# A change to a kernel

A Trainium2 kernel in raw Bass. Each change is traced through the code before it is run; then its result is given, and at the end why.

## The inputs

From the reference program:

~~~python
D_MODEL = 1024
BATCH = 1
SEQ = 1024
DEPTH = 2
N_META = 16
BLOCK = 128
PAD_FRONT = BLOCK - N_META
HEAD_DIM = 64
SB_HEADS = 4
DIFF_HEADS = 4
CONV_GROUPS = 8
SB_W = SB_HEADS * HEAD_DIM
DIFF_W = DIFF_HEADS * HEAD_DIM
CONV_W = CONV_GROUPS * HEAD_DIM
MIX_W = SB_W + DIFF_W + CONV_W
IN_COLS = 3 * SB_W + 3 * DIFF_W + 3 * CONV_W
DIFF_SUB = HEAD_DIM // 2
ROPE_DIM = DIFF_SUB // 4
ROPE_THETA = 500000.0
CONV_K = 3
N_EXPERTS = 16
N_GROUPS = 4
EXPERTS_PER_GROUP = N_EXPERTS // N_GROUPS
TOP_K = 2
D_FF_EXPERT = 128
ALPHA = (2.0 * DEPTH) ** 0.25
BETA_INIT = (8.0 * DEPTH) ** -0.25
LN_EPS = 1e-5
NEG_BIG = -1e30
kernel_name = "hybrid_sb_diff_conv_grouped_moe"
_drawn_inputs = setup_inputs
def setup_inputs(seed: int = 0) -> dict:
    key = jax.random.key(seed)
    ks = jax.random.split(key, 20)
    nrm = jax.random.normal
    f32 = jnp.float32
    return {
        "x": nrm(ks[0], (BATCH, SEQ, D_MODEL), f32),
        "meta_tokens": nrm(ks[1], (N_META, D_MODEL), f32),
        "w_in": nrm(ks[2], (DEPTH, D_MODEL, IN_COLS), f32) * D_MODEL ** -0.5,
        "conv_w": nrm(ks[3], (DEPTH, CONV_K, CONV_W), f32) * CONV_K ** -0.5,
        "lambda_q1": nrm(ks[4], (DEPTH, DIFF_SUB), f32) * 0.1,
        "lambda_k1": nrm(ks[5], (DEPTH, DIFF_SUB), f32) * 0.1,
        "lambda_q2": nrm(ks[6], (DEPTH, DIFF_SUB), f32) * 0.1,
        "lambda_k2": nrm(ks[7], (DEPTH, DIFF_SUB), f32) * 0.1,
        "diff_norm_g": 1.0 + 0.02 * nrm(ks[8], (DEPTH, HEAD_DIM), f32),
        "w_out": nrm(ks[9], (DEPTH, MIX_W, D_MODEL), f32) * MIX_W ** -0.5 * BETA_INIT,
        "ln1_g": 1.0 + 0.02 * nrm(ks[10], (DEPTH, D_MODEL), f32),
        "ln1_b": 0.02 * nrm(ks[11], (DEPTH, D_MODEL), f32),
        "router_w": nrm(ks[12], (D_MODEL, N_EXPERTS), f32) * D_MODEL ** -0.5,
        "router_bias": 0.01 * nrm(ks[13], (N_EXPERTS,), f32),
        "w_gate": nrm(ks[14], (DEPTH, N_EXPERTS, D_MODEL, D_FF_EXPERT), f32) * D_MODEL ** -0.5,
        "w_up": nrm(ks[15], (DEPTH, N_EXPERTS, D_MODEL, D_FF_EXPERT), f32) * D_MODEL ** -0.5,
        "w_down": nrm(ks[16], (DEPTH, N_EXPERTS, D_FF_EXPERT, D_MODEL), f32) * D_FF_EXPERT ** -0.5 * BETA_INIT,
        "ln2_g": 1.0 + 0.02 * nrm(ks[17], (DEPTH, D_MODEL), f32),
        "ln2_b": 0.02 * nrm(ks[18], (DEPTH, D_MODEL), f32),
    }
def setup_inputs(seed=0):
    import zlib
    import numpy as np
    out = dict(_drawn_inputs(seed))
    spreads = {}
    factors = {'lambda_q2': 7.088, 'diff_norm_g': 3.249}
    for name, (base, spread) in spreads.items():
        noise = np.random.default_rng([zlib.crc32(name.encode()), seed]).standard_normal(out[name].shape)
        drawn = base * np.exp(spread * noise) if base else spread * noise
        out[name] = __import__('jax').numpy.asarray(drawn.astype(out[name].dtype))
    for name, factor in factors.items():
        out[name] = (out[name] * factor).astype(out[name].dtype)
    return out
~~~

## The kernel

This version passes the check below. Parts that the changes do not touch are left out, as marked.

~~~python
import math
from contextlib import ExitStack
import numpy as np
import concourse.bass as bass
from concourse import mybir
F32 = mybir.dt.float32
F32R = mybir.dt.float32r
BF16 = mybir.dt.bfloat16
I32 = mybir.dt.int32
U32 = mybir.dt.uint32
ALU = mybir.AluOpType
ACT = mybir.ActivationFunctionType
AX = mybir.AxisListType.X
ds = bass.ds
P = 128
D = 1024
KD = D // P
SEQ = 1024
N_META = 16
# ... lines 20 to 22 left out
XT = SEQ // P
# ... lines 24 to 34 left out
N_EXP = 16
N_GRP = 4
FF = 128
BLOCKS = N_EXP + (2 * TOK - N_EXP) // P
# ... lines 39 to 45 left out
CONST_COLS = dict(ident=P, suffix=P, prefix=P, ones=P, rotate=P, negmask=P + 4, iota=P, tokid=TILES,
                  valid=TILES, prio16=16, prio4=4, thr=TILES, thr_blk=BLOCKS, half=1)
def const_slices():
    at, out = 0, {}
    for name, n in CONST_COLS.items():
        out[name] = slice(at, at + n)
        at += n
    return out, at
def shape_constants():
# ... lines 55 to 80 left out
    c[:, where["half"]] = -0.5
# ... lines 82 to 120 left out
class Map:
    def __init__(self, nc, at, end):
        self.nc, self.at, self.end = nc, at, end
    def put(self, name, shape, dt, size=4):
        n = size
        for s in shape[1:]:
            n *= s
        t = self.nc.alloc_sbuf_tensor_at(name, shape, dt, offset=self.at)
        self.at += (n + 31) // 32 * 32
        assert self.at <= self.end, (name, self.at, self.end)
        return t
def f32(ap):
    return ap.bitcast(F32)
def wait_apart(eng, sem, value, passed):
    eng.wait_ge(sem, value)
    eng.sem_inc(passed, 1)
# ... lines 137 to 147 left out
def build_trunk(nc, x, meta_tokens, w_in, conv_w, lambda_q1, lambda_k1, lambda_q2, lambda_k2,
                diff_norm_g, w_out, ln1_g, ln1_b, router_w, router_bias, w_gate, w_up, w_down,
                ln2_g, ln2_b, consts, rope, lam_consts, out):
    h_dram = nc.dram_tensor("h_rows", [ROWS, D], F32, kind="Internal").ap()
    h1_dram = nc.dram_tensor("h1_rows", [ROWS, D], F32, kind="Internal").ap()
    y_dram = nc.dram_tensor("y_slots", [BLOCKS * P, D], F32, kind="Internal").ap()
    ctx = ExitStack()
    with ctx:
# ... lines 156 to 165 left out
        router = m.put("router", [P, KD, N_EXP], F32)
        rbias = m.put("rbias", [P, N_EXP], F32)
        logits = m.put("logits", [P, TILES, N_EXP], F32)
# ... lines 169 to 177 left out
        m.at = (m.at + 63) // 64 * 64
        at0 = m.at
        act_hi = m.put("act_hi", [P, KD, ROWS], F32R)
        act_lo = m.put("act_lo", [P, KD, ROWS], F32R)
        under = m.at
        x_rows = Map(nc, under, end).put("x_rows", [P, TILES, D], F32)
# ... lines 184 to 186 left out
        after_qkv = a.at
        w_raw = [a.put(f"w_raw{b}", [P, KD, P], F32) for b in range(3)]
        w_hi = [a.put(f"w_hi{b}", [P, KD, P], F32R) for b in range(3)]
        w_lo = [a.put(f"w_lo{b}", [P, KD, P], F32R) for b in range(3)]
# ... lines 191 to 199 left out
        q_hi_at = b.at
# ... lines 201 to 208 left out
        after_k = t.at
# ... lines 210 to 223 left out
        t = Map(nc, q_hi_at, b.at)
        sq = t.put("sq", [P, TILES * 4, HD], F32)
        t = Map(nc, b.at, end)
# ... lines 227 to 229 left out
        wo_hi = c.put("wo_hi", [P, KD, D], F32R)
        wo_lo = c.put("wo_lo", [P, KD, D], F32R)
        after_wo = c.at
        wo_raw = [c.put(f"wo_raw{i}", [P, D], F32) for i in range(2)]
        ln_g = c.put("ln_g", [P, D], F32)
        ln_b = c.put("ln_b", [P, D], F32)
        res = [c.put(f"res{i}", [P, D], F32) for i in range(3)]
        nrm = [c.put(f"nrm{i}", [P, D], F32) for i in range(3)]
        h1_t = c.put("h1_t", [P, KD, P], F32)
        f = Map(nc, under, after_wo)
        y_a = [f.put(f"y_a{i}", [P, D], F32) for i in range(3)]
        y_b = [f.put(f"y_b{i}", [P, D], F32) for i in range(3)]
        d = Map(nc, at0, under)
        sel = d.put("sel", [P, TILES, N_EXP], F32)
        prb = d.put("prb", [P, TILES, N_EXP], F32)
        tmp = [d.put(f"tmp{i}", [P, TILES, BLOCKS], F32) for i in range(3)]
        pair = d.put("pair", [P, TILES * N_GRP, 6], F32)
        small = d.put("small", [P, 16, TILES, N_GRP], F32)
        onehot = [d.put(f"onehot{i}", [P, TILES, N_EXP], F32) for i in range(2)]
        member = d.put("member", [P, TILES, N_EXP], F32)
        before = d.put("before", [P, TILES + 1, N_EXP], F32)
        slots = d.put("slots", [P, TILES, N_EXP], F32)
        blk = d.put("blk", [P, 8, N_EXP], F32)
        cnt_ge = d.put("cnt_ge", [P, N_EXP, BLOCKS], F32)
# ... lines 254 to 264 stand in the diff
        xt_hi = [e.put(f"xt_hi{i}", [P, KD, P], F32R) for i in range(2)]
        xt_lo = [e.put(f"xt_lo{i}", [P, KD, P], F32R) for i in range(2)]
        hid = [e.put(f"hid{i}", [P, 3, FF], F32) for i in range(2)]
        hid_hi = [e.put(f"hid_hi{i}", [P, P], F32R) for i in range(2)]
        hid_lo = [e.put(f"hid_lo{i}", [P, P], F32R) for i in range(2)]
        ps = ctx.enter_context(nc.psum_tensor("ps", [P, 8, 512], F32))
        pre = {n: ctx.enter_context(nc.semaphore("pre_" + n)) for n in
               ("const", "vec", "trans", "hi", "lo", "h_saved", "y_filled", "pad")
# ... lines 273 to 280 left out
        with nc.Block() as block:
            @block.sync
            def _(sp_):
                sp_.dma_start(cst[:], consts).then_inc(pre["const"], 16)
                sp_.dma_start(router[:], router_w.rearrange("(k p) e -> p k e", p=P)).then_inc(pre["const"], 16)
                sp_.dma_start(rbias[:], router_bias.rearrange("(a e) -> a e", a=1).to_broadcast([P, N_EXP])) \
# ... lines 287 to 307 left out
            def _(dve):
# ... lines 309 to 314 left out
                for n in range(TILES):
                    for j in range(2):
                        dve.wait_ge(pre["hi"], 2 * n + j + 1)
                        dve.tensor_tensor(act_lo[:, 4 * j:4 * j + 4, n * P:(n + 1) * P],
                                          ps[:, 2 * (n % 4) + j, :].rearrange("p (k t) -> p k t", k=4),
                                          f32(act_hi[:, 4 * j:4 * j + 4, n * P:(n + 1) * P]),
                                          ALU.subtract).then_inc(pre["lo"], 1)
# ... lines 322 to 333 left out
        pool_passed, dve_passed, pe_passed = sem("pool_passed"), sem("dve_passed"), sem("pe_passed")
        with nc.Fori(0, DEPTH) as layer:
            L = ds(layer, 1)
# ... lines 337 to 340 left out
            with nc.Block() as block:
                @block.sync
                def _(sp_):
                    sp_.dma_start(taps[:], conv_w[L].rearrange("a p (j t) -> p (a j) t", t=3)).then_inc(taps_in, 16)
                    def load(tile, r, col):
                        sp_.wait_ge(w_lo_ready, tile + 1)
                        sp_.dma_start(w_raw[r][:], w_in[L, :, ds(col, P)].rearrange(
                            "a (k p) c -> p (a k) c", p=P)).then_inc(w_loaded[r], 16)
                    with sp_.Fori(0, QKV_TILES // 3) as i:
                        for r in range(3):
                            load(3 * i + r, r, (3 * i + r) * P)
                    with sp_.Fori(0, CONV_TILES) as j:
                        for r in range(3):
                            load(QKV_TILES + 3 * j + r, r, CONV0 + r * CONV_W + j * P)
                @block.gpsimd
                def _(pool):
                    pool.sem_inc(w_lo_ready, 3)
                    with pool.Fori(0, (QKV_TILES + 3 * CONV_TILES) // 3) as i:
                        for r in range(3):
                            tile = 3 * i + r
                            wait_apart(pool, acc_ready, 3 * tile + 3, pool_passed)
                            wait_apart(pool, w_loaded[r], 16 * (i + 1), pool_passed)
                            pool.tensor_copy(w_hi[r][:], w_raw[r][:]).then_inc(w_hi_ready, 1)
                            pool.wait_ge(w_hi_ready, tile + 1)
                            pool.tensor_tensor(w_lo[r][:], w_raw[r][:], f32(w_hi[r][:]), ALU.subtract) \
                                .then_inc(w_lo_ready, 1)
                @block.tensor
                def _(pe):
                    pe.sem_inc(acc_ready, 9)
                    with pe.Fori(0, (QKV_TILES + 3 * CONV_TILES) // 3) as i:
                        for r in range(3):
                            tile = 3 * i + r
                            pe.wait_ge(w_lo_ready, 3 + tile + 1)
                            for n, (c0, c1) in enumerate(CHUNKS):
                                pe.wait_ge(acc_taken[n], tile + 1)
                                for k in range(KD):
                                    last = three_passes(pe, ps[:, n, 0:c1 - c0], w_hi[r][:, k, :],
                                                        w_lo[r][:, k, :], act_hi[:, k, c0:c1],
                                                        act_lo[:, k, c0:c1], k == 0, k == KD - 1)
                                last.then_inc(acc_ready, 1)
                @block.scalar
                def _(act):
                    for n in range(3):
                        act.sem_inc(acc_taken[n], 1)
# ... lines 385 to 388 left out
                    with act.Fori(0, QKV_TILES // 3) as i:
                        for r in range(3):
                            for n, (c0, c1) in enumerate(CHUNKS):
                                take(3 * i + r, n, qkv[:, ds(3 * i + r, 1), c0:c1].rearrange("p a t -> p (a t)"))
                    with act.Fori(0, CONV_TILES) as j:
                        act.wait_ge(conv_done, j + 1)
                        for r, dst in enumerate((gate_b, gate_c)):
                            for n, (c0, c1) in enumerate(CHUNKS):
                                take(QKV_TILES + 3 * j + r, n, dst[:, c0:c1])
                @block.vector
                def _(dve):
                    dve.sem_inc(conv_done, 1)
# ... lines 401 to 403 left out
                    with dve.Fori(0, CONV_TILES) as j:
                        link = Link(dve, conv_link, 1 + 5 * j)
                        tile = QKV_TILES + 3 * j + 2
                        for n, (c0, c1) in enumerate(CHUNKS):
# ... lines 408 to 424 left out
                        dve.sem_inc(conv_done, 1)
# ... lines 426 to 434 left out
            DIAG = [n for n, s in enumerate(SB_STEPS) if s["diag"]]
            ENDS = [n for n, s in enumerate(SB_STEPS) if s["last"]]
# ... lines 437 to 439 left out
            with nc.Block() as block:
                @block.sync
                def _(sp_):
                    with sp_.If(layer < 1):
# ... lines 444 to 447 left out
                def _(pe):
                    for n in range(TILES):
                        rows = P if n < XT else N_META
                        if n >= 2:
                            pe.wait_ge(v_taken, n - 1)
                        for j in range(4):
                            tile = (SB_V, SB_V + 1, DF_V, DF_V + 1)[j]
                            last = pe.transpose(ps[0:rows, 6 + n % 2, j * P:(j + 1) * P],
                                                qkv[:, tile, n * P:n * P + rows], C["ident"])
                        last.then_inc(v_trans, 1)
                    pe.wait_ge(v_taken, TILES)
                    with pe.Fori(0, 2) as pr:
# ... lines 460 to 471 left out
                        def sums(n):
# ... lines 473 to 483 left out
                            for j, part in enumerate((sp_hi, sp_lo)):
# ... lines 485 to 515 left out
                def _(act):
                    for n in range(TILES):
                        rows = P if n < XT else N_META
                        act.wait_ge(v_trans, n + 1)
                        act.activation(v_rows[0:rows, n, :], ps[0:rows, 6 + n % 2, :], ACT.Copy).then_inc(v_taken, 1)
# ... lines 521 to 552 left out
                def _(pool):
# ... lines 554 to 557 left out
                    pool.sem_inc(tri_done, 4)
                    with pool.Fori(0, 2) as pr:
                        def low_triangle(buf, n, sem_in, sem_out):
                            r, lo = rows_of(SB_STEPS[n]), SB_STEPS[n]["lo"]
                            wait_apart(pool, sem_in, pr * S + n + 1, pool_passed)
# ... lines 563 to 565 left out
                        for n in range(S + 3):
                            if 0 <= n - 1 < S:
                                b = n - 1
                                s, r = SB_STEPS[b], rows_of(SB_STEPS[b])
                                if s["diag"]:
                                    low_triangle(sp[b % 2], b, sp_ready, sp_masked)
                                    wait_apart(pool, sp_masked, pr * len(DIAG) + DIAG.index(b) + 1, pool_passed)
                                wait_apart(pool, sp_ready, pr * S + b + 1, pool_passed)
                                wait_apart(pool, tri_done, pr * S + b - 1 + 4 if b >= 4 else pr * S + 4, pool_passed)
# ... lines 575 to 579 left out
                def _(dve):
                    dve.sem_inc(pv_done, 1)
                    dve.wait_ge(k_pad, 1)
                    with dve.Fori(0, 2) as pr:
# ... lines 584 to 586 left out
                        dve.tensor_tensor(k_lo[:, 0:TOK], qkv[:, ds(SB_K + pr, 1), :].rearrange("p a t -> p (a t)"),
                                          f32(k_hi[:, 0:TOK]), ALU.subtract).then_inc(q_lo_ready, 1)
# ... lines 589 to 598 left out
                        for n in range(S + 5):
# ... lines 600 to 606 left out
                            if 0 <= n - 3 < S:
# ... lines 608 to 612 left out
                                dve.tensor_tensor(part(wt[b % 4], b), part(zs[b % 4], b),
                                                  ps[0:rows_of(s), SUM + s["head"], s["lo"]:s["hi"]],
                                                  ALU.subtract).then_inc(tmp_ready, 1)
                            if 0 <= n - 2 < S:
                                b = n - 2
                                dve.wait_ge(sp_hi_ready, pr * S + b + 1)
                                dve.tensor_tensor(part(sp_lo[b % 4], b), part(sp[b % 2], b),
                                                  f32(part(sp_hi[b % 4], b)), ALU.subtract).then_inc(sp_lo_ready, 1)
# ... lines 621 to 642 left out
            with nc.Block() as block:
                @block.sync
                def _(sp_):
                    for n, v in enumerate((lambda_q1, lambda_k1, lambda_q2, lambda_k2)):
                        sp_.dma_start(lam_in[:, n, :], v[L].to_broadcast([P, SUB])).then_inc(df_loaded, 16)
                    sp_.dma_start(lam[:, 4:6], lam_consts[L].to_broadcast([P, 2])).then_inc(df_loaded, 16)
                    sp_.dma_start(norm_g[:], diff_norm_g[L].to_broadcast([P, HD])).then_inc(df_loaded, 16)
# ... lines 650 to 741 left out
                def _(pool):
                    pool.wait_ge(df_loaded, 16 * 8)
                    with pool.Fori(0, 2) as pr:
                        for j, first in enumerate((DF_Q, DF_K)):
                            wait_apart(pool, rot_taken, 2 * pr + j + 1, pool_passed)
# ... lines 747 to 749 left out
                def _(dve):
                    dve.wait_ge(df_loaded, 16 * 8)
                    dve.sem_inc(rot_taken, 1)
# ... lines 753 to 760 left out
                    with dve.Fori(0, 2) as pr:
                        LINKS = 2 * 3 + U * 5
                        link = Link(dve, df_link, 5 + pr * LINKS)
                        for j in range(2):
# ... lines 765 to 774 left out
                            else:
                                dve.tensor_tensor(k_lo[:, 0:N_META], rot_a[:, META0:TOK], f32(k_hi[:, 0:N_META]),
                                                  ALU.subtract)
                                dve.tensor_tensor(k_lo[:, N_META:TOK], rot_a[:, 0:SEQ], f32(k_hi[:, N_META:TOK]),
                                                  ALU.subtract).then_inc(dq_lo, 1)
                            dve.wait_ge(dq_lo, 2 * pr + j + 1)
                            dve.sem_inc(rot_taken, 1)
# ... lines 782 to 813 left out
            with nc.Block() as block:
# ... lines 815 to 819 left out
                    pool.tensor_tensor(rms[:], ms[:], C["half"].to_broadcast([P, TILES * 4]), ALU.pow) \
# ... lines 821 to 823 left out
                def _(pe):
                    pe.wait_ge(mix_normed, 1)
                    for n in range(TILES):
                        rows = P if n < XT else N_META
# ... lines 828 to 835 left out
                def _(act):
                    for j in range(CONV_TILES):
                        act.activation(act_hi[:, 4 + j, 0:TOK], conv_y[:, j, :], ACT.Copy).then_inc(conv_hi, 1)
                    for n in range(TILES):
                        rows = P if n < XT else N_META
                        act.wait_ge(mix_trans, n + 1)
                        act.activation(act_hi[:, 0:4, n * P:n * P + rows],
                                       ps[:, n % 2, :].rearrange("p (k t) -> p k t", k=4)[:, :, 0:rows],
                                       ACT.Copy).then_inc(mix_hi, 1)
                @block.vector
                def _(dve):
# ... lines 847 to 855 left out
                    for j in range(CONV_TILES):
                        dve.wait_ge(conv_hi, j + 1)
                        dve.tensor_tensor(act_lo[:, 4 + j, 0:TOK], conv_y[:, j, :], f32(act_hi[:, 4 + j, 0:TOK]),
                                          ALU.subtract)
                    for n in range(TILES):
                        rows = P if n < XT else N_META
                        dve.wait_ge(mix_hi, n + 1)
                        dve.tensor_tensor(act_lo[:, 0:4, n * P:n * P + rows],
                                          ps[:, n % 2, :].rearrange("p (k t) -> p k t", k=4)[:, :, 0:rows],
                                          f32(act_hi[:, 0:4, n * P:n * P + rows]), ALU.subtract).then_inc(mix_lo, 1)
# ... lines 866 to 873 left out
            def norm_statistics(dve, link, rows_in, st, var_sem):
                link(dve.bn_stats(st[:, 0:6], rows_in[:, 0:512]))
                link(dve.bn_stats(st[:, 6:12], rows_in[:, 512:1024]))
                dve.sem_inc(dve_passed, 1)
                link(dve.bn_aggr(st[:, 12:14], st[:, 0:12]))
                dve.tensor_scalar(st[:, 14:15], st[:, 13:14], EPS, None, ALU.add).then_inc(var_sem, 1)
            with nc.Block() as block:
                @block.sync
                def _(sp_):
                    with sp_.Fori(0, KD // 2) as i:
                        for r in range(2):
                            sp_.wait_ge(wo_lo_ready, 2 * i + r + 1)
                            sp_.dma_start(wo_raw[r][:], w_out[L, ds((2 * i + r) * P, P), :].rearrange(
                                "a p n -> p (a n)")).then_inc(wo_loaded[r], 16)
                    sp_.dma_start(ln_g[:], ln1_g[L].to_broadcast([P, D])).then_inc(ln_in, 16)
                    sp_.dma_start(ln_b[:], ln1_b[L].to_broadcast([P, D])).then_inc(ln_in, 16)
                    sp_.wait_ge(pre["h_saved"], 32)
                    with sp_.Fori(0, TILES // 3) as i:
# ... lines 892 to 896 left out
                def _(pool):
                    pool.wait_ge(ln_in, 32)
                    with pool.Fori(0, TILES // 3) as i:
                        for r in range(3):
                            n = 3 * i + r
                            pool.wait_ge(var_ready, n + 1)
                            pool.tensor_tensor(stat[:, r, 15:16], stat[:, r, 14:15], C["half"], ALU.pow) \
# ... lines 904 to 907 left out
                def _(pe):
                    pe.sem_inc(h1_trans, 6)
                    def project(n):
                        for half in range(2):
                            bank = 2 * (n % 3) + half
                            if half == 0 and n >= 3:
                                pe.wait_ge(res_ready, n - 2)
                            for k in range(KD):
                                if n == 0 and half == 0:
                                    pe.wait_ge(wo_lo_ready, 2 + k + 1)
                                cols = slice(512 * half, 512 * half + 512)
                                rows = slice(n * P, (n + 1) * P)
                                last = three_passes(pe, ps[:, bank, :], act_hi[:, k, rows], act_lo[:, k, rows],
                                                    wo_hi[:, k, cols], wo_lo[:, k, cols], k == 0, k == KD - 1)
                        last.then_inc(mix_ready, 1)
                    def route(n):
# ... lines 924 to 935 left out
                        for k in range(KD):
                            last = pe.matmul(ps[:, LG_BANK, 0:N_EXP], h1_t[:, k, :], router[:, k, :],
                                             start=k == 0, stop=k == KD - 1)
# ... lines 939 to 945 left out
                def _(act):
                    with act.Fori(0, KD // 2) as i:
# ... lines 948 to 951 left out
                    for r in range(3):
                        act.sem_inc(h1_saved[r], 16)
                    with act.Fori(0, TILES // 3) as i:
                        for r in range(3):
# ... lines 956 to 963 left out
                            act.activation(logits[:, ds(n, 1), :].rearrange("p a e -> p (a e)"),
                                           ps[:, LG_BANK, 0:N_EXP], ACT.Copy).then_inc(lg_taken, 1)
# ... lines 966 to 969 left out
                def _(dve):
                    dve.sem_inc(wo_lo_ready, 2)
                    dve.sem_inc(scaled, 3)
                    with dve.Fori(0, KD // 2) as i:
                        for r in range(2):
                            dve.wait_ge(wo_hi_ready, 2 * i + r + 1)
                            k = ds(2 * i + r, 1)
                            dve.tensor_tensor(wo_lo[:, k, :].rearrange("p a n -> p (a n)"), wo_raw[r][:],
                                              f32(wo_hi[:, k, :]).rearrange("p a n -> p (a n)"), ALU.subtract) \
# ... lines 979 to 990 left out
                    with dve.Fori(0, TILES // 3) as i:
                        link = Link(dve, ln_link, 12 * i)
                        for r in range(3):
# ... lines 994 to 997 left out
                            link(dve.tensor_scalar(nrm[r][:], res[r][:], stat[:, r, 12:13], stat[:, r, 15:16],
                                                   ALU.subtract, ALU.mult))
# ... lines 1000 to 1002 left out
            with nc.Block() as block:
# ... lines 1004 to 1008 left out
                def _(pe):
                    pe.wait_ge(rt_member, 1)
                    pe.matmul(ps[:, 0, 0:TILES * N_EXP], C["prefix"], member[:], start=True, stop=True)
                    pe.matmul(ps[:, 1, 0:TILES * N_EXP], C["ones"], member[:], start=True, stop=True) \
# ... lines 1013 to 1020 left out
                def _(dve):
                    link = Link(dve, rt_link)
                    tt, red = dve.tensor_tensor, dve.tensor_reduce
                    wide = [P, TILES, N_EXP]
# ... lines 1025 to 1036 left out
                    tt(sel[:], logits[:], over(col[0], wide), ALU.subtract).then_inc(rt_shifted, 1)
# ... lines 1038 to 1052 left out
                    first_max(sel[:], C["prio16"], N_EXP, onehot[0][:], 2, 3)
                    t0, t1 = tmp[0][:, :, 0:N_EXP], tmp[1][:, :, 0:N_EXP]
                    link(dve.tensor_scalar(t0, onehot[0][:], 4 * NEG, None, ALU.mult))
                    link(tt(sel[:], sel[:], t0, ALU.add))
                    first_max(sel[:], C["prio16"], N_EXP, onehot[1][:], 2, 3)
# ... lines 1058 to 1069 left out
                    for n in range(TILES):
                        link(tt(before[:, n + 1, :], before[:, n, :], ps[:, 1, n * N_EXP:(n + 1) * N_EXP], ALU.add))
                    link(tt(slots[:], ps[:, 0, 0:TILES * N_EXP].rearrange("p (t e) -> p t e", e=N_EXP),
# ... lines 1073 to 1075 left out
                    link(tt(ge, over(before[:, TILES, :], [P, N_EXP, TILES]),
                            C["thr"].unsqueeze(1).to_broadcast([P, N_EXP, TILES]), ALU.is_gt))
                    link(red(nb, ge, AX, ALU.add))
                    link(dve.tensor_scalar(nb, nb, 1.0, None, ALU.max))
                    link(dve.tensor_tensor_scan(cum, C["ones"][:, 0:N_EXP], nb, 0.0, ALU.mult, ALU.add))
                    link(tt(excl, cum, nb, ALU.subtract))
                    link(dve.tensor_scalar(start, excl, float(P), None, ALU.mult))
                    link(tt(slots[:], slots[:], start.unsqueeze(1).to_broadcast(wide), ALU.add))
                    cge = cnt_ge[:].rearrange("p e b -> p b e")
                    link(dve.tensor_scalar(tmp[2][:, 0, :], C["thr_blk"], 1.0 / P, -1.0, ALU.mult, ALU.add))
                    link(tt(cge, tmp[2][:, 0, :].unsqueeze(2).to_broadcast([P, BLOCKS, N_EXP]),
                            cum.unsqueeze(1).to_broadcast([P, BLOCKS, N_EXP]), ALU.is_ge))
                    link(red(tmp[2][:, 1, :], cge, AX, ALU.add))
                    word, ex_of, ex_cap = (tmp[k][:, 5:7, :].rearrange("p a b -> p (a b)") for k in range(3))
# ... lines 1090 to 1096 stand in the diff
                    link(dve.scalar_tensor_tensor(word[:, 1:], word[:, 1:], 16.0, ex_of[:, 1:], ALU.mult, ALU.add))
                    link(dve.scalar_tensor_tensor(pair_word[:], word[:, 2:BLOCKS + 2:2], 512.0,
                                                  word[:, 1:BLOCKS + 1:2], ALU.mult, ALU.add))
                    link(dve.tensor_scalar(col[12][:, 0:1], cum[:, N_EXP - 1:N_EXP], 0.5, None, ALU.mult))
                    link(tt(tmp[2][:, 4, :], col[12][:, 0:1].to_broadcast([P, BLOCKS]), tmp[2][:, 0, :], ALU.is_gt))
                    link(red(col[13][:, 0:1], tmp[2][:, 4, :], AX, ALU.add))
                    link(dve.tensor_scalar(counts[:, 0:1], col[13][:, 0:1], -2.0, None, ALU.add))
                    link(dve.tensor_copy(counts[:, 1:2], gathers[:, 0:1]))
# ... lines 1105 to 1129 left out
            sp_passed, act_passed = sem("sp_passed"), sem("act_passed")
            (e_gu_in, e_dn_in, idx_ready, gu_hi_ready, gu_lo_ready, dn_hi_ready, dn_lo_ready, xt_trans, xt_hi_ready, xt_lo_ready,
             gu_ready, e_exp, e_link, hid_ready, ht_trans, ht_hi_ready, ht_lo_ready, dn_ready, y_ready) = \
                map(sem, ("e_gu_in", "e_dn_in", "idx_ready", "gu_hi_ready", "gu_lo_ready", "dn_hi_ready", "dn_lo_ready", "xt_trans",
                          "xt_hi_ready", "xt_lo_ready", "gu_ready", "e_exp", "e_link", "hid_ready", "ht_trans",
                          "ht_hi_ready", "ht_lo_ready", "dn_ready", "y_ready"))
            XT_BANK, GU_BANK, HT_BANK, DN_BANK = 0, 2, 4, 5
            def loop_turns(eng):
                return eng.value_load(counts[0:1, 0:1], min_val=MIN_BLOCKS // 2 - 2, max_val=BLOCKS // 2 - 2)
            def step_words(eng, i):
                v = eng.value_load(pair_word[0:1, ds(i, 1)], min_val=0, max_val=2 ** 18 - 1)
                return [((v >> at) & 15, (v >> (at + 4)) & 1, (v >> (at + 5)) & 15) for at in (0, 9)]
# ... lines 1142 to 1160 stand in the diff
                        wait_apart(pool, xt_trans, 2 * b_ + 2, pool_passed)
                        pool.tensor_copy(idx[u][:], tokmap[:, ds(b_, 1)]).then_inc(idx_ready, 1)
# ... lines 1163 to 1171 stand in the diff
                    gathered = pe.value_load(counts[0:1, 1:2], min_val=0, max_val=(DEPTH - 1) * 16 * BLOCKS // 2)
                    pe.sem_inc(xt_trans, 4)
                    pe.sem_inc(gu_ready, 2)
                    pe.sem_inc(dn_ready, 2)
                    def rows_in(b_, u, i):
                        pe.wait_ge(xg_in[u], gathered + 16 * i + 16)
                        pe.wait_ge(xt_lo_ready, 2 * b_ + 1)
                        for j in range(2):
                            if j:
                                pe.wait_ge(xt_lo_ready, 2 * b_ + 2)
                            for k in range(4):
                                kk = 4 * j + k
                                last = pe.transpose(ps[:, XT_BANK + j, k * P:(k + 1) * P],
# ... lines 1185 to 1192 stand in the diff
                            last = three_passes(pe, ps[:, GU_BANK + u, 0:2 * FF], xt_hi[u][:, k, :], xt_lo[u][:, k, :],
                                                gu_hi[:, ds(kd + k, 1), :, :], gu_lo[:, ds(kd + k, 1), :, :],
                                                k == 0, k == KD - 1)
                        last.then_inc(gu_ready, 1)
                    def hidden_in(b_, u):
                        pe.wait_ge(hid_ready, 2 + b_ + 1)
                        pe.wait_ge(ht_lo_ready, b_ + 1)
# ... lines 1200 to 1209 stand in the diff
                    rows_in(0, 0, 0)
                    rows_in(1, 1, 0)
                    words = step_words(pe, 0)
                    gate_up(0, 0, words[0][2])
                    rows_in(2, 0, 1)
                    with pe.Fori(0, turns) as i:
                        words = step_words(pe, i)
                        for r in range(2):
                            b_, u = 2 * i + 1 + r, (1 + r) % 2
                            ex, _new, before_ex = words[r]
                            gate_up(b_, u, ex)
# ... lines 1221 to 1223 left out
                    words = step_words(pe, turns) + step_words(pe, turns + 1)
                    for r in range(3):
                        b_, u = 2 * turns + 1 + r, (1 + r) % 2
                        ex, _new, before_ex = words[r]
                        gate_up(b_, u, ex)
                        hidden_in(b_ - 1, 1 - u)
                        if r == 0:
                            rows_in(b_ + 2, u, turns + 1)
                        down(b_ - 1, 1 - u, before_ex)
                    hidden_in(b_, u)
                    down(b_, u, ex)
# ... lines 1235 to 1242 left out
                def _(act):
# ... lines 1244 to 1247 left out
                    def gate_up_high(ex, par, b_):
                        act.wait_ge(e_gu_in, 32 * ex + 32)
                        act.wait_ge(gu_ready, 2 + b_)
                        for j in range(2):
                            last = act.activation(gu_hi[:, ds(par * KD, KD), j, :],
                                                  e_raw[:, ds(3 * par + j, 1), :]
                                                  .rearrange("p a (k f) -> p (a k) f", f=FF), ACT.Copy)
                            last.then_inc(gu_hi_ready, 1)
                    def down_high(ex, par, b_):
                        act.wait_ge(e_dn_in, 16 * ex + 16)
                        act.wait_ge(dn_ready, 2 + b_)
                        act.activation(dn_hi[:, ds(par * D, D)],
                                       e_raw[:, ds(3 * par + 2, 1), :].rearrange("p a n -> p (a n)"), ACT.Copy) \
                            .then_inc(dn_hi_ready, 1)
                    def gate_exp(b_, u):
                        act.wait_ge(gu_ready, 2 + b_ + 1)
                        act.activation(hid[u][:, 0, :], ps[:, GU_BANK + u, 0:FF], ACT.Exp, scale=-1.0) \
# ... lines 1265 to 1269 left out
                                       ACT.Copy).then_inc(y_ready, 1)
                        act.wait_ge(y_ready, 1 + b_ + 1)
                        act.dma_start(y_dram[ds(b_ * P, P), :], y_out[u][:]).then_inc(y_saved[u], 16)
                    act.wait_ge(pre["y_filled"], 16 * -(-(BLOCKS - MIN_BLOCKS) // XT))
                    turns = loop_turns(act)
                    for u in range(2):
                        act.sem_inc(y_saved[u], 16)
                    act.sem_inc(y_ready, 1)
# ... lines 1278 to 1299 stand in the diff
                            step(2 * i + 1 + r, (1 + r) % 2, i, words[r], True)
                    words = step_words(act, turns)
                    step(2 * turns + 1, 1, turns, words[0], True)
                    step(2 * turns + 2, 0, turns, words[1], False)
                    b_, u, i = 2 * turns + 3, 1, turns + 1
                    gate_exp(b_, u)
                    ht_high(b_ - 1, 1 - u)
                    y_take(b_ - 1, 1 - u, i)
                    ht_high(b_, u)
                    y_take(b_, u, i)
                    for u in range(2):
                        wait_apart(act, y_saved[u], 16 * turns + 48, act_passed)
                @block.vector
                def _(dve):
                    def xt_low(b_, u):
                        for j in range(2):
                            dve.wait_ge(xt_hi_ready, 2 * b_ + j + 1)
                            part = slice(4 * j, 4 * j + 4)
                            dve.tensor_tensor(xt_lo[u][:, part, :], ps[:, XT_BANK + j, :].rearrange("p (k t) -> p k t", k=4),
                                              f32(xt_hi[u][:, part, :]), ALU.subtract).then_inc(xt_lo_ready, 1)
                    def ht_low(b_, u):
                        dve.wait_ge(ht_hi_ready, b_ + 1)
                        dve.tensor_tensor(hid_lo[u][:], ps[:, HT_BANK, 0:P], f32(hid_hi[u][:]), ALU.subtract) \
                            .then_inc(ht_lo_ready, 1)
                    def gate_up_low(ex, par):
                        for j in range(2):
                            dve.wait_ge(gu_hi_ready, 2 * ex + j + 1)
                            last = dve.tensor_tensor(gu_lo[:, ds(par * KD, KD), j, :],
                                                     e_raw[:, ds(3 * par + j, 1), :]
# ... lines 1329 to 1339 stand in the diff
                        link(dve.tensor_scalar(hid[u][:, 1, :], hid[u][:, 0, :], 1.0, None, ALU.add))
                        link(dve.reciprocal(hid[u][:, 0, :], hid[u][:, 1, :]))
                        link(dve.tensor_tensor(hid[u][:, 1, :], ps[:, GU_BANK + u, 0:FF], hid[u][:, 0, :], ALU.mult))
                        dve.scalar_tensor_tensor(hid[u][:, 2, :], ps[:, GU_BANK + u, FF:2 * FF],
# ... lines 1344 to 1351 stand in the diff
                    xt_low(0, 0)
# ... lines 1353 to 1372 stand in the diff
                            step(2 * i + 1 + r, (1 + r) % 2, words[r], True)
                    words = step_words(dve, turns)
                    step(2 * turns + 1, 1, words[0], True)
                    step(2 * turns + 2, 0, words[1], False)
                    b_, u = 2 * turns + 3, 1
                    ht_low(b_ - 1, 1 - u)
                    hidden(b_, u)
# ... lines 1380 to 1385 left out
            with nc.Block() as block:
                @block.sync
                def _(sp_):
                    sp_.dma_start(ln_g[:], ln2_g[L].to_broadcast([P, D])).then_inc(f_ln_in, 16)
                    sp_.dma_start(ln_b[:], ln2_b[L].to_broadcast([P, D])).then_inc(f_ln_in, 16)
                    with sp_.Fori(0, TILES // 3) as i:
# ... lines 1392 to 1396 left out
                def _(pool):
                    pool.wait_ge(f_ln_in, 32)
                    def gather(n, r):
                        wait_apart(pool, f_summed, n + 1, pool_passed)
                        pool.tensor_copy(f_idx_t[r][:, 0:1], slot_u[:, 0, ds(n, 1)])
                        pool.tensor_copy(f_idx_t[r][:, 1:2], slot_u[:, 1, ds(n, 1)]).then_inc(f_idx, 1)
                        wait_apart(pool, f_idx, n + 1, pool_passed)
                        for k, y in enumerate((y_a, y_b)):
                            pool.indirect_dma_start(y[r][:], None, y_dram, bass.IndirectOffsetOnAxis(
                                ap=f_idx_t[r][:, k:k + 1], axis=0)).then_inc(fy_in[r], 16)
                    def finish(n, r):
                        pool.wait_ge(f_var, n + 1)
                        pool.tensor_tensor(stat[:, r, 15:16], stat[:, r, 14:15], C["half"], ALU.pow).then_inc(f_rstd, 1)
# ... lines 1410 to 1413 left out
                    with pool.Fori(0, TILES // 3 - 1) as i:
# ... lines 1415 to 1421 left out
                def _(pe):
                    pe.sem_inc(f_trans, 6)
                    with pe.Fori(0, TILES // 3) as i:
# ... lines 1425 to 1435 left out
                def _(act):
                    for r in range(3):
                        act.sem_inc(f_saved[r], 32)
# ... lines 1439 to 1449 left out
                    with act.Fori(0, TILES // 3 - 1) as i:
# ... lines 1451 to 1458 left out
                def _(dve):
                    dve.sem_inc(f_summed, 3)
                    dve.sem_inc(f_scaled, 3)
                    dve.sem_inc(f_lo, 6)
                    dve.wait_ge(f_ln_in, 32)
                    with dve.Fori(0, TILES // 3) as i:
                        link = Link(dve, f_link, 15 * i)
                        for r in range(3):
# ... lines 1467 to 1476 left out
                            link(dve.tensor_scalar(nrm[r][:], res[r][:], stat[:, r, 12:13], stat[:, r, 15:16],
                                                   ALU.subtract, ALU.mult))
                            dve.tensor_tensor(nrm[r][:], nrm[r][:], ln_g[:], ALU.mult).then_inc(f_scaled, 1)
                            for j in range(2):
                                dve.wait_ge(f_hi, 2 * n + j + 1)
                                dve.tensor_tensor(act_lo[:, 4 * j:4 * j + 4, ds(n * P, P)],
                                                  ps[:, 2 * r + j, :].rearrange("p (k t) -> p k t", k=4),
                                                  f32(act_hi[:, 4 * j:4 * j + 4, ds(n * P, P)]), ALU.subtract) \
# ... lines 1485 to 1488 left out
_INS = ["x", "meta_tokens", "w_in", "conv_w", "lambda_q1", "lambda_k1", "lambda_q2", "lambda_k2", "diff_norm_g",
        "w_out", "ln1_g", "ln1_b", "router_w", "router_bias", "w_gate", "w_up", "w_down", "ln2_g", "ln2_b"]
def kernel(**inputs):
# ... lines 1492 to 1505 left out
    args.append(nc.dram_tensor("out_0_dram", (1, SEQ, D), _mybir.dt.float32, kind="ExternalOutput").ap())
# ... lines 1507 to 1509 left out
~~~

## The check

Each version is built for the chip and then run in the instruction-level simulator with its race detector on. The run must end, and the outputs must be finite and agree with the reference within bounds. A version can fail by a data race, a semaphore race, a deadlock, NaN or inf, wrong values, a read of memory that it has not written, or a refusal by the build. The simulator fills memory that was never written with NaN and refuses most reads of bytes that still belong to an earlier tile.

## Change 1, to the kernel above

~~~diff
--- before.py
+++ after.py
@@ -254,11 +254,11 @@
         at_pos = [d.put(f"at_pos{i}", [P, TILES, P], F32) for i in range(2)]
         at_blk = [d.put(f"at_blk{i}", [P, TILES, 2, BLOCKS], F32) for i in range(2)]
         e = Map(nc, under, end)
-        e_raw = e.put("e_raw", [P, 2 * 3, D], F32)
-        gu_hi = e.put("gu_hi", [P, 2 * KD, 2, FF], F32R)
-        gu_lo = e.put("gu_lo", [P, 2 * KD, 2, FF], F32R)
-        dn_hi = e.put("dn_hi", [P, 2 * D], F32R)
-        dn_lo = e.put("dn_lo", [P, 2 * D], F32R)
+        e_raw = e.put("e_raw", [P, 3 * 3, D], F32)
+        gu_hi = e.put("gu_hi", [P, 3 * KD, 2, FF], F32R)
+        gu_lo = e.put("gu_lo", [P, 3 * KD, 2, FF], F32R)
+        dn_hi = e.put("dn_hi", [P, 3 * D], F32R)
+        dn_lo = e.put("dn_lo", [P, 3 * D], F32R)
         y_out = [e.put(f"y_out{i}", [P, D], F32) for i in range(2)]
         e = Map(nc, at0, under)
         xg = [e.put(f"xg{i}", [P, D], F32) for i in range(2)]
@@ -1090,7 +1090,7 @@
                     link(dve.memset(word, 0.0))
                     link(dve.memset(ex_of, N_EXP - 1.0))
                     link(dve.tensor_scalar(ex_of[:, 0:BLOCKS], tmp[2][:, 1, :], N_EXP - 1.0, None, ALU.min))
-                    link(dve.tensor_scalar(ex_cap, ex_of, N_EXP - 2.0, None, ALU.min))
+                    link(dve.tensor_scalar(ex_cap, ex_of, N_EXP - 3.0, None, ALU.min))
                     n = 2 * BLOCKS - 1
                     link(tt(word[:, 1:], ex_cap[:, 1:], ex_cap[:, 0:n], ALU.subtract))
                     link(dve.scalar_tensor_tensor(word[:, 1:], ex_of[:, 0:n], 2.0, word[:, 1:], ALU.mult, ALU.add))
@@ -1142,19 +1142,22 @@
             with nc.Block() as block:
                 @block.sync
                 def _(sp_):
-                    with sp_.Fori(0, N_EXP // 2) as i:
-                        for u in range(2):
-                            ex = i * 2 + u
-                            wait_apart(sp_, gu_lo_ready, ex + 1, sp_passed)
-                            sp_.wait_ge(e_gu_in, 32 * ex)
-                            for j, wsrc in enumerate((w_gate, w_up)):
-                                sp_.dma_start(e_raw[:, 3 * u + j, :].rearrange("p (k f) -> p k f", f=FF),
-                                              wsrc[L, ds(ex, 1)].rearrange("a e (k p) f -> p (a e k) f", p=P)) \
-                                    .then_inc(e_gu_in, 16)
-                            wait_apart(sp_, dn_lo_ready, ex + 1, sp_passed)
-                            sp_.wait_ge(e_dn_in, 16 * ex)
-                            sp_.dma_start(e_raw[:, 3 * u + 2, :], w_down[L, ds(ex, 1)].rearrange("a e f n -> (a e f) n")) \
-                                .then_inc(e_dn_in, 16)
+                    def load(ex, u):
+                        wait_apart(sp_, gu_lo_ready, ex + 1, sp_passed)
+                        sp_.wait_ge(e_gu_in, 32 * ex)
+                        for j, wsrc in enumerate((w_gate, w_up)):
+                            sp_.dma_start(e_raw[:, 3 * u + j, :].rearrange("p (k f) -> p k f", f=FF),
+                                          wsrc[L, ds(ex, 1)].rearrange("a e (k p) f -> p (a e k) f", p=P)) \
+                                .then_inc(e_gu_in, 16)
+                        wait_apart(sp_, dn_lo_ready, ex + 1, sp_passed)
+                        sp_.wait_ge(e_dn_in, 16 * ex)
+                        sp_.dma_start(e_raw[:, 3 * u + 2, :], w_down[L, ds(ex, 1)].rearrange("a e f n -> (a e f) n")) \
+                            .then_inc(e_dn_in, 16)
+                    with sp_.Fori(0, N_EXP // 3) as i:
+                        for u in range(3):
+                            load(i * 3 + u, u)
+                    for ex in range(N_EXP // 3 * 3, N_EXP):
+                        load(ex, ex % 3)
                 @block.gpsimd
                 def _(pool):
                     def rows(b_, u):
@@ -1163,9 +1166,30 @@
                         wait_apart(pool, idx_ready, b_ + 1, pool_passed)
                         pool.indirect_dma_start(xg[u][:], None, h1_dram, bass.IndirectOffsetOnAxis(
                             ap=idx[u][:], axis=0)).then_inc(xg_in[u], 16)
-                    with pool.Fori(0, loop_turns(pool) + 2) as i:
-                        for u in range(2):
-                            rows(2 * i + u, u)
+                    def down_low(ex, at):
+                        wait_apart(pool, dn_hi_ready, ex + 1, pool_passed)
+                        pool.tensor_tensor(dn_lo[:, ds(at * D, D)],
+                                           e_raw[:, ds(3 * at + 2, 1), :].rearrange("p a n -> p (a n)"),
+                                           f32(dn_hi[:, ds(at * D, D)]), ALU.subtract).then_inc(dn_lo_ready, 1)
+                    def new_down_low(word):
+                        ex, new, _before = word
+                        with pool.If(new > 0):
+                            down_low(ex + 2, (ex + 2) % 3)
+                    turns = loop_turns(pool)
+                    pool.sem_inc(dn_lo_ready, 3)
+                    for n in range(4):
+                        rows(n, n % 2)
+                        if n < 3:
+                            down_low(n, n)
+                    with pool.Fori(0, turns) as i:
+                        words = step_words(pool, i)
+                        for r in range(2):
+                            b_, u = 2 * i + 1 + r, (1 + r) % 2
+                            rows(b_ + 3, u ^ 1)
+                            new_down_low(words[r])
+                    words = step_words(pool, turns)
+                    new_down_low(words[0])
+                    new_down_low(words[1])
                 @block.tensor
                 def _(pe):
                     turns = loop_turns(pe)
@@ -1185,8 +1209,8 @@
                                                     xg[u][:, kk * P:(kk + 1) * P], C["ident"])
                             last.then_inc(xt_trans, 1)
                     def gate_up(b_, u, ex):
-                        kd = (ex & 1) * KD
-                        pe.wait_ge(gu_lo_ready, ex + 3)
+                        kd = (ex % 3) * KD
+                        pe.wait_ge(gu_lo_ready, ex + 4)
                         pe.wait_ge(xt_lo_ready, 2 + 2 * b_ + 2)
                         pe.wait_ge(hid_ready, b_ + 1)
                         for k in range(KD):
@@ -1200,10 +1224,10 @@
                         pe.transpose(ps[:, HT_BANK, 0:P], hid[u][:, 2, :], C["ident"]).then_inc(ht_trans, 1)
                     def down(b_, u, ex):
                         pe.wait_ge(ht_lo_ready, 1 + b_ + 1)
-                        pe.wait_ge(dn_lo_ready, ex + 3)
+                        pe.wait_ge(dn_lo_ready, ex + 4)
                         pe.wait_ge(y_ready, b_ + 1)
                         for half in range(2):
-                            cols = ds((ex & 1) * D + 512 * half, 512)
+                            cols = ds((ex % 3) * D + 512 * half, 512)
                             last = three_passes(pe, ps[:, DN_BANK + half, :], hid_hi[u][:], hid_lo[u][:],
                                                 dn_hi[:, cols], dn_lo[:, cols], True, True)
                         last.then_inc(dn_ready, 1)
@@ -1278,22 +1302,23 @@
                     xt_high(act, 0, 0)
                     gate_up_high(0, 0, 0)
                     xt_high(act, 1, 1)
+                    down_high(0, 0, 0)
                     gate_up_high(1, 1, 0)
-                    down_high(0, 0, 0)
                     down_high(1, 1, 0)
                     gate_exp(0, 0)
                     xt_high(act, 2, 0)
+                    gate_up_high(2, 2, 0)
+                    down_high(2, 2, 0)
                     def step(b_, u, i, word, more):
                         ex, new, _before = word
-                        with act.If(new > 0):
-                            gate_up_high(ex + 1, (ex + 1) & 1, b_)
                         gate_exp(b_, u)
                         ht_high(b_ - 1, 1 - u)
                         if more:
                             xt_high(act, b_ + 2, u)
                         y_take(b_ - 1, 1 - u, i)
                         with act.If(new > 0):
-                            down_high(ex + 1, (ex + 1) & 1, b_)
+                            gate_up_high(ex + 2, (ex + 2) % 3, b_)
+                            down_high(ex + 2, (ex + 2) % 3, b_)
                     with act.Fori(0, turns) as i:
                         words = step_words(act, i)
                         for r in range(2):
@@ -1329,11 +1354,6 @@
                                                      .rearrange("p a (k f) -> p (a k) f", f=FF),
                                                      f32(gu_hi[:, ds(par * KD, KD), j, :]), ALU.subtract)
                         last.then_inc(gu_lo_ready, 1)
-                    def down_low(ex, par):
-                        dve.wait_ge(dn_hi_ready, ex + 1)
-                        dve.tensor_tensor(dn_lo[:, ds(par * D, D)],
-                                          e_raw[:, ds(3 * par + 2, 1), :].rearrange("p a n -> p (a n)"),
-                                          f32(dn_hi[:, ds(par * D, D)]), ALU.subtract).then_inc(dn_lo_ready, 1)
                     def hidden(b_, u):
                         link = Link(dve, e_link, 3 * b_)
                         dve.wait_ge(e_exp, b_ + 1)
@@ -1344,8 +1364,7 @@
                                                  gatemap[:, ds(b_, 1)], hid[u][:, 1, :], ALU.mult, ALU.mult) \
                             .then_inc(hid_ready, 1)
                     turns = loop_turns(dve)
-                    dve.sem_inc(gu_lo_ready, 2)
-                    dve.sem_inc(dn_lo_ready, 2)
+                    dve.sem_inc(gu_lo_ready, 3)
                     dve.sem_inc(xt_lo_ready, 2)
                     dve.sem_inc(hid_ready, 2)
                     dve.sem_inc(ht_lo_ready, 1)
@@ -1353,20 +1372,17 @@
                     gate_up_low(0, 0)
                     xt_low(1, 1)
                     gate_up_low(1, 1)
-                    down_low(0, 0)
-                    down_low(1, 1)
                     hidden(0, 0)
                     xt_low(2, 0)
+                    gate_up_low(2, 2)
                     def step(b_, u, word, more):
                         ex, new, _before = word
-                        with dve.If(new > 0):
-                            gate_up_low(ex + 1, (ex + 1) & 1)
                         ht_low(b_ - 1, 1 - u)
                         hidden(b_, u)
                         if more:
                             xt_low(b_ + 2, u)
                         with dve.If(new > 0):
-                            down_low(ex + 1, (ex + 1) & 1)
+                            gate_up_low(ex + 2, (ex + 2) % 3)
                     with dve.Fori(0, turns) as i:
                         words = step_words(dve, i)
                         for r in range(2):
~~~

### Trace

1. The diff, hunk by hunk.
- Hunk 1 grows `e_raw`, `gu_hi`, `gu_lo`, `dn_hi`, `dn_lo` from two expert slots to three.
- Hunk 2 lowers the `ex_cap` limit from 14 to 13, which moves where the `new` bit is set.
- Hunk 3 makes the SP loads run over `u` in 0..2 (15 experts looped, expert 15 apart), with `gu_lo_ready`, `dn_lo_ready`, `e_gu_in`, `e_dn_in`.
- Hunk 4 moves `down_low` from the Vector engine to Pool, interleaved with `rows`, and Pool gives the 3 credits on `dn_lo_ready`.
- Hunks 5 and 6: PE indexes by `ex % 3` and waits for `ex + 4`.
- Hunk 7: ACT preamble reordered, expert 2 added, in-step loads become `ex + 2`.
- Hunks 8 to 10: DVE drops `down_low`, credits `gu_lo_ready` by 3, adds `gate_up_low(2, 2)`.

2. Space. The new sizes per partition are `e_raw` 9·4096 = 36864, `gu_hi` and `gu_lo` 24576 each, `dn_hi` and `dn_lo` 12288 each, `y_out` 8192; total 118784 bytes above `under`. `act_hi` and `act_lo` take 73728 below `under`. The base `at0` and `end` depend on left-out lines, so the total cannot be formed. Constants of 980 columns are 3920 bytes and the printed persistent tiles are small, so nothing printed shows an overflow.

3. Word encoding. Every expert has at least one block because `nb` is maxed with 1, so `ex_of` rises by steps of one. With the cap at 13, `new` is 1 at the first block of experts 1..13, and `ex + 2` then covers 3..15. Experts 0, 1, 2 come from the preamble. Each expert is converted exactly once.

4. Raw slot reuse. SP `load(3, 0)` waits `gu_lo_ready` ≥ 4, which is 3 credits plus expert 0's low part, and likewise `dn_lo_ready` ≥ 4. A middle trip, `ex` = 8, waits for 9 = 3 + 6, so expert 5, in the same slot 2, is consumed. The last, `ex` = 15 in slot 0, waits for 16 = 3 + 13, so expert 12 is consumed. The reuse counts agree.

5. Converted slot reuse. At the first block `b_` of expert `ex`, slot `(ex + 2) % 3` held `ex - 1`, last used by block `b_ - 1`. `act.wait_ge(gu_ready, 2 + b_)` needs the gate-ups of blocks 0..`b_ - 1`, and `act.wait_ge(dn_ready, 2 + b_)` needs their downs. The low writers wait on `gu_hi_ready` or `dn_hi_ready`, which come after those waits. PE's `ex + 4` equals 3 credits plus `ex + 1` conversions. No overwrite appears here.

6. Engine legality. Pool's new `tensor_tensor` reads `e_raw` and `dn_hi` and writes `dn_lo`, all in SBUF, so the rule that GpSimd cannot touch PSUM is not met. Its read of ACT's data follows `wait_apart(pool, dn_hi_ready, ex + 1, ...)`. A register `% 3` is new where `& 1` stood; the printed lines do not show whether the builder accepts it, so no fault rests on it.

7. Start of Pool's queue. In order: `rows(0, 0)`, `down_low(0, 0)`, `rows(1, 1)`, `down_low(1, 1)`, `rows(2, 0)`, `down_low(2, 2)`, `rows(3, 1)`. `rows(0)` waits `xt_trans` ≥ 2 and passes on PE's 4 credits. `down_low(0, 0)` then waits `dn_hi_ready` ≥ 1. Can that increment arrive before `rows(1, 1)` is issued?

8. Source of `dn_hi_ready`. Its printed incrementer is `down_high` on ACT. The new preamble is `xt_high(act, 0, 0)`, `gate_up_high(0, 0, 0)`, `xt_high(act, 1, 1)`, `down_high(0, 0, 0)`. The first two can finish: PE transposes block 0 after `xg_in[0]`, and `e_gu_in` reaches 32 from SP's first loads. Then ACT meets `xt_high(act, 1, 1)`. The body is left out, but it supplies `xt_hi_ready` for block 1, on which DVE's `xt_low` waits with 3 and 4 before subtracting from `XT_BANK + j`. It must take block 1's transposes out of PSUM, so it has to wait for `xt_trans` past block 1's part.

9. Source of those transposes. PE runs `rows_in(0, 0, 0)` then `rows_in(1, 1, 0)`, whose first line is `pe.wait_ge(xg_in[u], gathered + 16 * i + 16)` with `u` = 1, `i` = 0. In layer 0 `gathered` is 0, so `xg_in[1]` must reach 16. Its increment is the `indirect_dma_start` inside `rows(1, 1)` on Pool, which sits behind `down_low(0, 0)`.

10. The circle. Pool waits for `dn_hi_ready` = 1. ACT gives it only after `xt_high(act, 1, 1)`. ACT there waits for PE's block 1 transposes. PE waits for `xg_in[1]` = 16, which Pool has not issued. Could a credit open it? Before the change DVE waited for `ex + 1` on `dn_hi_ready` with no offset, and ACT's credits just before the preamble go only to `y_saved` and `y_ready`, so the count starts at 0. Could the old order have had it? Old Pool held only `rows`, issuing 0 and 1 on credits, and DVE called `down_low(0, 0)` after `xt_low(1, 1)`; that had no circle.

11. Remaining places. DVE stops in `xt_low(1, 1)` at `xt_hi_ready` ≥ 3. SP can load experts 0..2 and then stops at expert 3, since `dn_lo_ready` stays at 3. Neither feeds the circle. The loop body's `rows(b_ + 3, u ^ 1)` with `b_` = 1, `u` = 1 gives block 4 in slot 0, and the last trip gathers up to `2 * turns + 3`, the final block; these are never reached.

12. Weighing. The four-engine wait does not depend on timing or on the routing, because it lies in the preamble of the first layer. The unprinted space total and the register modulo are weaker doubts that would show at the build. The one inference is that `xt_high` waits for its own block's transposes, which its role requires. The forecast is a hang in the expert block of layer 0, with Pool stopped at its first `down_low`.

Verdict before the run: it deadlocks (chance of passing: 4 in 100).

### Result

The version deadlocked.

~~~text
DeadlockException: Deadlock detected!
simulate(): machine quiescent with 17 timeline(s) still parked — deadlock:
  core 0 I-6457: parked on SemWait { wait: SyncWait { sync_type: semaphore, id: 226, ant_name: Some("dn_lo_ready"), wait_mode: sem_ge_reg, wait_value: None, wait_reg: Some("SP_tmp_6439") }, receive_overhead_ns: 0 }
  core 0 I-6542: parked on SemWait { wait: SyncWait { sync_type: semaphore, id: 225, ant_name: Some("dn_hi_ready"), wait_mode: sem_ge_imm, wait_value: Some(1), wait_reg: None }, receive_overhead_ns: 8 }
  core 0 I-6835: parked on SemWait { wait: SyncWait { sync_type: semaphore, id: 118, ant_name: Some("xg_in1"), wait_mode: sem_ge_reg, wait_value: None, wait_reg: Some("PE_tmp_6821") }, receive_overhead_ns: 12 }
  core 0 I-7948: parked on SemWait { wait: SyncWait { sync_type: semaphore, id: 227, ant_name: Some("xt_trans"), wait_mode: sem_ge_imm, wait_value: Some(7), wait_reg: None }, receive_overhead_ns: 4 }
  core 0 I-8507: parked on SemWait { wait: SyncWait { sync_type: semaphore, id: 228, ant_name: Some("xt_hi_ready"), wait_mode: sem_ge_imm, wait_value: Some(3), wait_reg: None }, receive_overhead_ns: 7 }
[cut]
~~~

## Trying a fix

Step 10 found this circle. The message shows `dn_hi_ready` parked at 1, `xg_in1` parked on PE, `xt_trans` at 7 and `xt_hi_ready` at 3; `dn_lo_ready` parks SP as a consequence. Pool must issue each gather before the `down_low` that indirectly needs it, as its loop does.

~~~diff
--- before.py
+++ after.py
@@ -1178,8 +1178,8 @@
                     turns = loop_turns(pool)
                     pool.sem_inc(dn_lo_ready, 3)
-                    for n in range(4):
-                        rows(n, n % 2)
-                        if n < 3:
-                            down_low(n, n)
+                    rows(0, 0)
+                    for n in range(3):
+                        rows(n + 1, (n + 1) % 2)
+                        down_low(n, n)
                     with pool.Fori(0, turns) as i:
                         words = step_words(pool, i)
~~~

`rows(1, 1)` now passes on the four `xt_trans` credits before `down_low(0, 0)` waits, so ACT can reach `down_high(0, 0, 0)`. `rows(2, 0)` and `rows(3, 1)` wait only for the transposes of blocks 0 and 1, and both precede `down_low(2, 2)`. Counts and tile sizes stay the same. The remaining risk is a race or wrong index in the three-slot code that the hang hid; the traced reuse counts make that less likely. Chance of passing: 87 in 100.

The patched version passed the check.

The run confirms that the circle is gone and that the three-slot code ends without a reported race; the patched version was not run on a chip. The patch cures the fault. It gives up little: each preamble `down_low` now stands behind one more gather. In the forecast, "wait only" is false: `rows` also waits on `idx_ready`. Pool's order was not the only possible cure: ACT's `down_high(0, 0, 0)` before `xt_high(act, 1, 1)` would likely serve too, by removing the need; this was not run.

## Why change 1 failed

The deciding rule comes from the code: each engine's stream passes its waits in order, so no wait may depend on work behind it. The Trainium skill's page "Debugging Trainium Hangs" lists an unsatisfiable set of semaphore waits as a cause of hangs. Before the change, the low part ran on the Vector engine, and Pool's gathers stood behind no conversion. A chip would hang in the same circle; not run.

The trace in hindsight. Steps 7 to 10 decided it and hold. Step 12 miscounts: the circle has three engines, Pool, ACT and PE; the Vector engine only follows, as step 11 says. Its "one inference" is also short: the `gathered` of 0 in step 9 rests on the left-out lines that set `gathers`. Step 8 rested on the left-out body of `xt_high`, supposing that it waits for its own block's transposes; the parked value 7 = 4 + 2 + 1 confirms this. The doubts of steps 2 and 6, about the space total and the register `% 3`, are settled for the build, since the program reached the simulator. The run of the patched version supports the slot and credit counts of steps 3 to 5.

To carry over. When work with a wait is moved onto an engine whose other work feeds other engines, follow the new wait through each engine's stream back to its source. Check that no link needs work standing behind that wait in the same stream.
